# A change to a kernel

A Trainium2 kernel in raw Bass. Each change is traced through the code before it is run; then its result is given, and at the end why.

## The inputs

From the reference program:

~~~python
D_MODEL = 1024
BATCH = 1
SEQ = 256
DEPTH = 1
MEM_LEN = 256
D_MIX = D_MODEL
SSD_DIM = D_MIX // 2
SSD_HEAD_DIM = 64
SSD_HEADS = SSD_DIM // SSD_HEAD_DIM
SSD_GROUPS = 2
SSD_STATE = 64
CONV_K = 4
CHUNK = 128
SB_DIM = D_MIX - SSD_DIM
SB_HEAD_DIM = 64
SB_HEADS = SB_DIM // SB_HEAD_DIM
Q_BLOCK = 128
XA_HEADS = 4
XA_HEAD_DIM = 128
XA_DIM = XA_HEADS * XA_HEAD_DIM
D_FF = 4 * D_MODEL
EPS = 1e-5
GN = SSD_GROUPS * SSD_STATE
CONV_DIM = SSD_DIM + 2 * GN
IN_DIM = SSD_DIM + CONV_DIM + SSD_HEADS + 3 * SB_DIM
DEPTH_2 = 2
N_MIXERS = 2
N_CONV_LAYERS = (DEPTH_2 + N_MIXERS - 1) // N_MIXERS
N_NSA_LAYERS = DEPTH_2 // N_MIXERS
CONV_WIDTH = 31
N_HEADS = 16
HEAD_DIM = 64
N_KV = 4
GROUP = N_HEADS // N_KV
ROT_DIM = HEAD_DIM // 4
ROPE_THETA = 500000.0
CMP_LEN = 32
CMP_STRIDE = 16
CMP_HIDDEN = 256
SEL_LEN = 64
SEL_TOPK = 16
WINDOW = 512
D_FF_2 = 2816
FFN_CONV_WIDTH = 3
EPS_2 = 1e-6
PROJ_SIZES = (N_HEADS * HEAD_DIM,) + (N_KV * HEAD_DIM,) * 6 + (3 * N_HEADS,)
def setup_inputs(seed=0):
    out = dict(first_inputs(seed))
    for name, value in second_inputs(seed + 1).items():
        if name != "x":
            out[name + "_2"] = value
    return out
def setup_inputs(seed=0):
    import zlib
    import numpy as np
    out = dict(_drawn_inputs(seed))
    spreads = {}
    factors = {'conv_b': 3.416,
     'ssd_norm_g': 4.237,
     'sb_norm_g': 4.076,
     'norm_xa_g': 8.0,
     'norm_mem_g': 8.0,
     'norm_ff_g': 3.09,
     'conv_b_pw1_2': 3.88,
     'conv_ln_b_2': 4.075,
     'nsa_q_norm_2': 8.0,
     'nsa_kc_norm_2': 8.0,
     'nsa_ks_norm_2': 8.0,
     'nsa_kw_norm_2': 8.0,
     'nsa_pe_k_2': 8.0,
     'ffn_b_dw_2': 4.377}
    for name, (base, spread) in spreads.items():
        noise = np.random.default_rng([zlib.crc32(name.encode()), seed]).standard_normal(out[name].shape)
        drawn = base * np.exp(spread * noise) if base else spread * noise
        out[name] = __import__('jax').numpy.asarray(drawn.astype(out[name].dtype))
    for name, factor in factors.items():
        out[name] = (out[name] * factor).astype(out[name].dtype)
    return out
~~~

## The kernel

This version passes the check below. Parts that the changes do not touch are left out, as marked.

~~~python
from contextlib import ExitStack
import numpy as np
import concourse.bass as bass
from concourse import mybir
P = 128
T = 256
TT = T // P
D = 1024
KD = D // P
CH = 1024
RAW = 6
SPL = 4
AHEAD = 3
SSD_TILES, SSD_HEADS, SB_HEADS = 4, 8, 8
XA_HEADS = 4
# ... lines 16 to 22 stand in the diff
F32 = mybir.dt.float32
F32R = mybir.dt.float32r
ALU = mybir.AluOpType
ACT = mybir.ActivationFunctionType
AX = mybir.AxisListType.X
LAYERS = [("xbc", 6), ("q", 4), ("k", 4), ("z", 4), ("v", 4), ("mem_k", 4), ("mem_v", 4), ("w_out", 8),
          ("xq", 4), ("xo", 4), ("ff", 2 * FF_TILES), ("pw1", 16), ("pw2", 8), ("ffn0", 3 * UP_TILES),
          ("nsa_kc", 2), ("nsa_vc", 2), ("nsa_ks", 2), ("nsa_kw", 2), ("nsa_q", 2),
          ("ck_w1", 4), ("cv_w1", 4), ("nsa_q2", 6), ("nsa_v", 4), ("nsa_out", 8), ("ffn1", 3 * UP_TILES)]
START = {}
_n = 0
for _name, _count in LAYERS:
    START[_name] = _n
    _n += _count
# ... lines 37 to 43 stand in the diff
_n = 0
for _name, _count in VECTORS:
    VCOL[_name] = _n
    _n += _count
# ... lines 48 to 54 stand in the diff
    CCOL[_name] = _n
    _n += _count
N_CONST = _n
SMALLS = [("w_dt", 8 * 8), ("w_gate", 8 * 48), ("ck_w2", 2 * P), ("cv_w2", 2 * P)]
SCOL = {}
# ... lines 60 to 64 left out
NORMS = ["mix", "mem", "ssd", "sb", "xa", "ff", "final", "mix2_0", "ln", "ffn2_0", "mix2_1", "ffn2_1"]
# ... lines 66 to 73 left out
PREPS = ["mix", "xa", "ff", "mix2_0", "ffn2_0", "mix2_1", "ffn2_1"]
PREP = {n: i for i, n in enumerate(PREPS)}
GAIN = {"mix": "mix_g", "xa": "xa_g", "ff": "ff_g", "mix2_0": "mix2_g", "mix2_1": "mix2_g",
# ... lines 77 to 79 left out
SUMMED = ["xa", "ff", "ffn2_0", "ffn2_1"]
def program(nc, x_d, mem_d, stream_d, vec_d, const_d, small_d, out_d):
    stack = ExitStack()
    with stack:
# ... lines 84 to 86 left out
        def sem(name):
            if name not in sems:
                sems[name] = stack.enter_context(nc.semaphore(name))
            return sems[name]
# ... lines 91 to 98 left out
        VEC = sb("VEC", [P, N_VEC])
# ... lines 100 to 108 left out
        def group(specs):
            inner = ExitStack()
            got = {n: sb(n, s, dt, inner) for n, s, dt in specs}
            inner.close()
            return got
        A = group([("XP", [P, 6, T + 4], F32), ("CV", [P, 6, T], F32), ("XB", [P, 6, T], F32),
# ... lines 115 to 129 left out
        XC = MEM[:, 4:8, :].rearrange("p k t -> p (k t)").rearrange("p (a n) -> p a n", a=2)
        XCD = CV[:, 4:6, :].rearrange("p k t -> p (k t)")
        CBM, ACL, DS, DSX = (A[n] for n in ("CBM", "ACL", "DS", "DSX"))
        ST = SQ[:, 7]
        SBE = MEM[:, 0:4, :].rearrange("p k t -> p (k t)").rearrange("p (a n) -> p a n", a=2)
# ... lines 135 to 144 stand in the diff
        GU, UH, UL, TA, APD, CA, SA, VA = (C[n] for n in ("GU", "UH", "UL", "TA", "AP_", "CA", "SA", "VA"))
        E = group([("HS", [P, 6, 2, T], F32),
                   ("QN", [P, 8, T], F32), ("QP", [P, 8, T], F32), ("KN", [P, 2, T], F32), ("KR", [P, 4, T], F32),
                   ("KCV", [P, 4, T], F32), ("CBUF", [P, 2, 4, T], F32),
                   ("NV", [P, TT, 512], F32), ("GT", [P, TT, 48], F32), ("RSN", [P, TT], F32),
# ... lines 150 to 156 left out
        big = stack.enter_context(nc.psum_tensor("big", [P, 4, 512], F32))
# ... lines 158 to 164 left out
        dve_chain, act_chain, pool_chain = sem("dve_chain"), sem("act_chain"), sem("pool_chain")
        def vec(name, i=0):
            return VEC[:, VCOL[name] + i:VCOL[name] + i + 1]
        def gain(name, k):
            return vec(GAIN[name], 8 * int(name[-1]) + k if name[-2] == "_" else k)
        def x_count(name, k):
            return 8 * (PREP[name] - 1) + k + 1
        def con(name, a=0, b=None):
            w = dict(CONSTS)[name]
            return CON[:, CCOL[name] + a:CCOL[name] + (w if b is None else b)]
# ... lines 175 to 179 left out
        for name, count in [("xbc", 6), ("q", 4), ("k", 4), ("z", 4), ("v", 2), ("mem_k", 4), ("mem_v", 2),
                            ("w_out", 8), ("xq", 4), ("xo", 8), ("ff", FF_TILES), ("pw1", 16), ("pw2", 8),
# ... lines 182 to 185 left out
        def ff_up(j):
            return START["ff"] + (0 if j == 0 else 2 * j - 1)
        def ff_down(j):
            return START["ff"] + (2 * j + 2 if j < FF_TILES - 1 else 2 * FF_TILES - 1)
        class Chain:
            def __init__(self, eng, sem_):
                self.eng, self.sem, self.base, self.k, self.turn, self.per = eng, sem_, 0, 0, None, 0
            def add(self, ins):
                self.k += 1
                ins.then_inc(self.sem, 1)
                return self.value()
# ... lines 197 to 199 left out
            def link(self, ins):
                self.eng.wait_ge(self.sem, self.add(ins))
# ... lines 202 to 210 left out
        class Splitter:
# ... lines 212 to 217 left out
            def in_loop(self, turn, per_turn, cs):
                self.one(turn, per_turn, cs)
# ... lines 220 to 223 left out
        XSTAT = DSX[:, :].rearrange("p (s a t) -> p s a t", s=3, a=2)
# ... lines 225 to 267 left out
        def pe_nsa(pe, tile, token_part, three, rstd_columns, chunk_ready, acc_ready):
            def head_sums(n):
# ... lines 270 to 273 left out
                pe.matmul(mis[:, 0, 0:w], con("block_ones"), SH[:, n % 2, 0:w], start=True, stop=True,
                          skip_group_check=True).then_inc(sem("hn_ps"), 1)
            def rotate(n):
# ... lines 277 to 280 left out
                pe.matmul(mis[:, 1, 0:T], con("rope"), x, start=True, stop=True,
# ... lines 282 to 309 left out
            def turn_hidden():
                pe.wait_ge(sem("h1t_done"), 2)
                for i in range(4):
                    ins = pe.transpose(big[:, 0, P * i:P * i + 60], H1T[0:60, i // 2, P * (i % 2):P * (i % 2) + P],
                                       con("ident")[0:60, 0:60])
# ... lines 315 to 358 left out
            def scores(i):
# ... lines 360 to 363 left out
                for q, o, n in ((slice(P, T), 0, T), (slice(0, P), T, P)):
                    for e in range(2):
                        h = slice(64 * e, 64 * e + 64)
# ... lines 367 to 372 left out
            def turn(i):
# ... lines 374 to 376 left out
                for e in range(2):
                    for b in range(3):
                        c = (b + 1) % 3
                        ins = pe.transpose(mis[:, e, c * P:c * P + P], PP(i)[:, e, b * P:b * P + P], con("ident"))
                ins.then_inc(sem("at_t"), 1)
            def outputs(i):
                j, br = i // 2, i % 2
                o = acc[:, j % 2, 0:T]
                if br == 0:
                    q = slice(32 * (j % 4), 32 * (j % 4) + 32)
# ... lines 387 to 399 left out
            def turn_compressed():
                pe.wait_ge(acc_free, TILE["nsa_out"])
                pe.wait_ge(sem("pc_done"), 1)
                for s_ in range(2):
                    for tt in range(TT):
                        ins = pe.transpose(acc[:, 1, s_ * T + tt * P:s_ * T + tt * P + P],
                                           PC.rearrange("p (t j) n -> p t (j n)", t=2)[:, tt, s_ * P:s_ * P + P],
                                           con("ident"))
# ... lines 408 to 417 left out
        def act_nsa(act, ch, sp, rstd):
# ... lines 419 to 444 left out
            def z_high(kv):
                act.wait_ge(sem("zf_done"), kv + 1)
                act.activation(ZH[:, kv], ZF[:, kv], ACT.Copy).then_inc(sem("zh_done"), 1)
# ... lines 448 to 478 left out
            for i in range(STEPS + 5):
                if i < STEPS:
# ... lines 481 to 483 left out
                    for e in range(2):
                        for tt, (a, b) in ((1, (0, T)), (0, (T, P + T))):
                            ins = act.activation(PP(i)[:, e, a:b], big[:, 2 * (i % 2) + e, a:b], ACT.Exp,
                                                 bias=RM3[:, i % 3, e, 2 - 2 * tt:3 - 2 * tt],
# ... lines 488 to 491 left out
                if i == 2:
                    act.wait_ge(sem("pct_ps"), 1)
                    act.activation(PCT.rearrange("p s t -> p (s t)"), acc[:, 1, :], ACT.Copy).then_inc(sem("pct_done"), 1)
                if i >= 6 and i % 2 == 0:
                    j = (i - 6) // 2
                    act.wait_ge(sem("at_o"), 2 * j + 2)
                    act.activation(YH[:, j], acc[:, j % 2, 0:T], ACT.Copy).then_inc(yh_ready, 1)
        def dve_nsa(dve, ch, sp, used, scaled, rstd_done):
# ... lines 500 to 502 left out
            dve.tensor_copy(NCR[:, :, :], con("neg_causal").unsqueeze(1).broadcast_to([P, 2, P])).then_inc(
# ... lines 504 to 514 left out
            def rotated(n):
# ... lines 516 to 519 left out
                link(dve.tensor_tensor(T1[:, n % 2], x, con("cos"), ALU.mult))
                dve.wait_ge(sem("rope_ps"), n + 1)
                dve.tensor_tensor(T2[:, n % 2], mis[:, 1, 0:T], con("sin"), ALU.mult).then_inc(sem("hrot_read"), 1)
                if n < 4:
                    dve.wait_ge(sem("hrot_read"), n + 1)
                    dve.tensor_tensor(KR[:, n], T1[:, n % 2], T2[:, n % 2], ALU.add).then_inc(sem("kr_done"), 1)
            def positions(kv):
# ... lines 527 to 533 left out
                dve.wait_ge(dve_chain, last)
# ... lines 535 to 545 left out
            def hidden_turned():
# ... lines 547 to 556 left out
                dve.wait_ge(dve_chain, last)
                dve.sem_inc(sem("hrep_done"), 1)
            def compressed():
# ... lines 560 to 562 left out
                dve.tensor_tensor(VB[:, :, :], big[:, 1, 0:T].rearrange("p (s d) -> p s d", s=2),
                                  con("v_mask").unsqueeze(1).broadcast_to([P, 2, P]), ALU.mult).then_inc(sem("vb_done"), 1)
# ... lines 565 to 649 left out
        def pool_nsa(pool):
# ... lines 651 to 655 left out
            for n in range(4, NORMED):
                pool.wait_ge(sem("hrot_read"), n + 1)
                pool.tensor_tensor(QP[:, n - 4], T1[:, n % 2], T2[:, n % 2], ALU.add).then_inc(sem("hp_done"), 1)
            for i in range(STEPS):
# ... lines 660 to 665 left out
                for c, n, tt in ((0, 2, 1), (2, 1, 0)):
                    pool.tensor_tensor(g[:, :, c:c + n], inverse[:, :, tt:tt + 1].broadcast_to([P, 2, n]),
                                       gate[:, :, tt:tt + 1].broadcast_to([P, 2, n]), ALU.mult).then_inc(sem("at_rg"), 1)
# ... lines 669 to 674 left out
        def _(sp):
            sp.dma_start(VEC[:], vec_d).then_inc(sem("vec_loaded"), 16)
# ... lines 677 to 702 left out
        def _(pe):
# ... lines 704 to 726 left out
            def rstd_columns(out, name):
                pe.wait_ge(rstd_ready, NORM[name] + 1)
                for tt in range(TT):
                    ins = pe.matmul(out[:, tt:tt + 1], RS[:, tt * P:tt * P + P], con("ident", 0, 1), start=True, stop=True,
                                    skip_group_check=True)
                ins.then_inc(sem("rst_ps"), 1)
            def tile(c, t, hi, lo, base=None, slot=None, bank=None, first=False, norm=None):
# ... lines 734 to 736 left out
                if not first:
# ... lines 738 to 746 left out
            def token_part(c0, t0, hi, lo, i, halves=range(2)):
                if i == 0 and 0 in halves:
# ... lines 749 to 751 left out
                if 0 in halves:
                    chunk_ready(c)
                for k in halves:
# ... lines 755 to 762 left out
                if 1 in halves:
# ... lines 764 to 775 left out
            for j in range(6):
                c = START["xbc"] + j
                tile(c, j, XH, XL, base=xl0 if j == 0 else None, first=j < 2, norm="mix" if j == 0 else None)
# ... lines 779 to 797 left out
            for c in range(TT):
                for j in range(4):
                    ins = pe.transpose(big[:, c, j * P:j * P + P], XB[:, j, c * P:c * P + P], con("ident"))
                ins.then_inc(sem("xs_ps"), 1)
            for c in range(TT):
                for g in range(2):
                    h = slice(64 * g, 64 * g + 64)
# ... lines 805 to 807 left out
            pe.transpose(big[:, 3, 256:384], XB[:, 4, 0:P], con("ident")).then_inc(sem("bt_ps"), 1)
# ... lines 809 to 811 left out
            for c in range(TT):
                pe.matmul(mis[:, 1, 32 + 8 * c:40 + 8 * c], con("tri"), AN[:, c, :], start=True, stop=True,
# ... lines 814 to 818 left out
            for c in range(TT):
                for h in range(8):
                    ins = pe.matmul(big[:, 2 * c + h // 4, (h % 4) * P:(h % 4 + 1) * P], ABC[:, c, h, :], con("tri"),
# ... lines 822 to 840 left out
            def within(c, h):
                p = h // 2
                half = slice(64 * (h % 2), 64 * (h % 2) + 64)
# ... lines 844 to 846 left out
            def carried(h):
                p, gs = h // 2, slice(64 * (h // 4), 64 * (h // 4) + 64)
                half = slice(64 * (h % 2), 64 * (h % 2) + 64)
# ... lines 850 to 863 left out
            def later(h):
                pe.wait_ge(sem("sb_sp"), h + 1)
                z, s = big[:, h % 2, :], SBP[:, h % 2, :]
                pe.matmul(z[:, 0:T], con("neg_upto"), s[:, 0:T], start=False, stop=True, skip_group_check=True)
                pe.matmul(z[:, P:T], con("neg_ones"), s[:, T:T + P], start=False, stop=True, skip_group_check=True)
                pe.matmul(z[:, T:T + P], con("neg_upto"), s[:, T:T + P], start=False, stop=True,
                          skip_group_check=True).then_inc(sem("sb_c"), 1)
            def outputs(h):
                half, p = slice(64 * (h % 2), 64 * (h % 2) + 64), h // 2
# ... lines 873 to 879 left out
            for i in range(SB_HEADS + 2):
# ... lines 881 to 884 left out
                if i < SB_HEADS - 2:
                    token_part(START["mem_v"], TILE["mem_v"], YH, YL, i // 2 + 1, halves=[i % 2])
# ... lines 887 to 903 left out
            def xa_turn(h):
# ... lines 905 to 907 left out
                for m in range(2):
                    for tt in range(TT):
                        ins = pe.transpose(big[:, 2, m * T + tt * P:m * T + tt * P + P],
                                           SEG_P(h)[:, tt, m * P:m * P + P], con("ident"))
# ... lines 912 to 942 left out
            def wide(c, slot, us, first, last):
                chunk_ready(c)
                for m in range(KD):
                    o = big[:, m // 2, (m % 2) * T:(m % 2) * T + T]
                    ins = three(o, slot, m * P, UH[:, us], UL[:, us], first and m % 2 == 0, last)
# ... lines 948 to 951 left out
            C0, T0 = START["ff"], TILE["ff"]
            tile(C0, T0, XH, XL, base=(xl_ready, 8 * PREP["ff"]))
            summed_squares("ff")
# ... lines 955 to 971 left out
            sum_squares("final")
            acc_ready(TILE["pw1"])
            idle_passes(TILE["pw1"], 11)
            def gated(j):
# ... lines 976 to 996 stand in the diff
                return pe.matmul(mis[:, 1, 0:T], ONES[:, :], CX[:, j], start=j == 0, stop=j == KD - 1,
# ... lines 998 to 1011 stand in the diff
            acc_ready(TILE["pw2"])
            idle_passes(TILE["pw2"], 18)
            for j in range(KD):
                tile(START["pw2"] + j, TILE["pw2"] + j, YH, YL, base=(yl_ready, Y_BASE["pw2"]) if j == 0 else None)
            def ffn(i):
# ... lines 1017 to 1021 left out
                def step(c, tl, uc, cs, ts, us, first):
                    tile(c, tl, XH, XL, slot=cs % SPL, bank=ts % 2)
                    tile(c + 1, tl + 1, XH, XL, slot=(cs + 1) % SPL, bank=(ts + 1) % 2)
                    pe.wait_ge(u_low, uc)
                    wide(c + 2, (cs + 2) % SPL, us % 2, first, False)
                for t, js in turns_of_up(pe):
                    cs, ts, us = C0 + 3 * js - 1, T0 + 2 * js, base_u + js
                    step(plus(t, 12, cs), plus(t, 8, ts), plus(t, 4, us), cs, ts, js - 1, js == 1)
# ... lines 1030 to 1039 left out
        def _(act):
            ch = Chain(act, act_chain)
            link = ch.link
            def high(turn, per, cs):
                act.wait_ge(raw_loaded[cs % RAW], plus(turn, 16 * per // RAW, 16 * (cs // RAW + 1)))
                if cs >= SPL:
                    act.wait_ge(w_used, plus(turn, per, cs - SPL + 1))
                act.activation(WH[:, cs % SPL], WR[:, cs % RAW], ACT.Copy).then_inc(w_high, 1)
            sp = Splitter(high)
            def prep_one(name, k):
# ... lines 1050 to 1053 left out
                act.activation(XH[:, k], X[:, k], ACT.Copy, scale=gain(name, k)).then_inc(xh_ready, 1)
# ... lines 1055 to 1058 left out
            def rstd(name, out):
                act.wait_ge(nps_ready, NORM[name] + 1)
                e = EPS[:, int(NORM[name] > NORM["final"]):int(NORM[name] > NORM["final"]) + 1]
                link(act.activation(LNV[:, :], mis[:, 0, 0:T], ACT.Ln, bias=e, scale=1.0 / NORM_DIM.get(name, D)))
                act.activation(out[:, :], LNV[:, :], ACT.Exp, scale=-0.5).then_inc(rstd_ready, 1)
            def y_high(stage, k):
                act.wait_ge(gy_ready, GY_BASE[stage] + k + 1)
                act.activation(YH[:, k], GY[:, k], ACT.Copy).then_inc(yh_ready, 1)
# ... lines 1067 to 1073 left out
            link(act.activation(EAL[:, :], VEC[:, VCOL["a_log"]:VCOL["a_log"] + 8], ACT.Exp))
# ... lines 1075 to 1094 left out
            act.activation(DTE[:, :, :], DTE[:, :, :], ACT.Ln, bias=1.0).then_inc(sem("dte_done"), 1)
# ... lines 1096 to 1105 left out
            def sb_soft(h):
# ... lines 1107 to 1110 left out
                act.activation(e, e, ACT.Ln, bias=1.0).then_inc(sem("sb_ln"), 1)
# ... lines 1112 to 1140 left out
            def xa_exp(h):
                act.wait_ge(sem("xa_nm"), h + 1)
                for tt in range(TT):
                    ch.add(act.activation(SEG_P(h)[:, tt, :], big[:, h % 2, tt * T:tt * T + T], ACT.Exp,
                                          bias=XSTAT[:, 0, h % 2, tt:tt + 1], accum_out=XSTAT[:, 1, h % 2, tt:tt + 1]))
                act.wait_ge(act_chain, ch.value())
                act.sem_inc(sem("xa_p"), 1)
            for i in range(XA_HEADS + 3):
# ... lines 1149 to 1152 left out
                if 2 <= i <= XA_HEADS + 1:
                    h = i - 2
                    act.wait_ge(sem("xa_t"), h + 1)
                    act.activation(XPT(h).rearrange("p m t -> p (m t)"), big[:, 2, :],
                                   ACT.Copy).then_inc(sem("xa_pt"), 1)
                if i >= 3:
                    h = i - 3
                    act.wait_ge(sem("xa_o"), h + 1)
                    act.activation(YH[:, h], XO(h), ACT.Copy).then_inc(yh_ready, 1)
            for i in range(4):
                sp.to(START["xo"] + i + 1 + AHEAD)
                prep_one("ff", 2 * i)
                prep_one("ff", 2 * i + 1)
            gu_ready, u_high = sem("gu_ready"), sem("u_high")
            def u_split(turn, per, us):
                act.wait_ge(gu_ready, plus(turn, per, us + 1))
                act.activation(UH[:, us % 2], GU[:, us % 2], ACT.Copy).then_inc(u_high, 1)
            C0 = START["ff"]
            sp.to(C0 + 1 + AHEAD)
            rstd("ff", RS)
# ... lines 1173 to 1185 left out
                sp.to(C0 + 2 * j + 1 + AHEAD)
            sp.to(START["pw1"] + AHEAD)
            for k in range(KD):
                if k % 2 == 0:
                    act.wait_ge(sem("x_res"), k // 2 + 1)
# ... lines 1191 to 1200 stand in the diff
            for j in range(8):
                sp.to(C0 + 2 * j + 1 + AHEAD)
                act.wait_ge(acc_free, TILE["pw1"] + 2 * j + 1)
# ... lines 1204 to 1212 stand in the diff
                act.activation(SQ[:, k], CX[:, k], ACT.Square).then_inc(sq_ready, 1)
            rstd("ln", RS2)
            for k in range(KD):
                act.wait_ge(gy_ready, GY_BASE["pw2"] + k + 1)
                silu = ch.add(act.activation(GY[:, k], GY[:, k], ACT.Silu, bias=vec("ln_b", k), scale=vec("ln_g", k)))
                if k >= 1:
                    act.wait_ge(act_chain, silu - 1)
                    act.activation(YH[:, k - 1], GY[:, k - 1], ACT.Copy).then_inc(yh_ready, 1)
            act.wait_ge(act_chain, silu)
            act.activation(YH[:, KD - 1], GY[:, KD - 1], ACT.Copy).then_inc(yh_ready, 1)
# ... lines 1223 to 1225 left out
            def ffn(i):
# ... lines 1227 to 1237 left out
                for t, js in turns_of_up(act):
                    cs = C0 + 3 * js - 1
                    if isinstance(t, int):
                        sp.to(cs + 2 + AHEAD)
                        silu(0, js)
                        u_split(0, 0, base_u + js)
                        sp.to(cs + 3 + AHEAD)
                    else:
                        sp.in_loop(t, 12, cs + 3)
                        sp.in_loop(t, 12, cs + 4)
                        silu(t, js)
                        u_split(t, 4, base_u + js)
                        sp.in_loop(t, 12, cs + 5)
# ... lines 1251 to 1255 left out
            act_nsa(act, ch, sp, rstd)
# ... lines 1257 to 1261 left out
        def _(dve):
            ch = Chain(dve, dve_chain)
            link = ch.link
            def low(turn, per, cs):
                dve.wait_ge(w_high, plus(turn, per, cs + 1))
                dve.tensor_tensor(WL[:, cs % SPL], WR[:, cs % RAW], WH[:, cs % SPL].bitcast(F32),
# ... lines 1268 to 1281 left out
            def add_square(name, k, before=[0]):
# ... lines 1283 to 1285 left out
                if k > 1:
                    dve.wait_ge(dve_chain, before[0])
                ins = dve.tensor_tensor(SSUM[:, :], SQ[:, 0] if k == 1 else SSUM[:, :], SQ[:, k], ALU.add)
                if k < KD - 1:
                    before[0] = ch.add(ins)
                else:
                    ins.then_inc(sem("ssum_ready"), 1)
            def residual(ts, k, name):
                dve.tensor_tensor(X[:, k], acc[:, ts % 2, 0:T], X[:, k], ALU.add).then_inc(x_ready, 1)
# ... lines 1295 to 1311 left out
            def conv_in(j):
                x = lambda i: XP[:, j, i:i + T]
                w = lambda i: vec("conv_w", 4 * j + i)
                link(dve.tensor_scalar(CV[:, j], x(0), w(0), vec("conv_b", j), ALU.mult, ALU.add))
                for i in range(1, 4):
                    ins = dve.scalar_tensor_tensor(CV[:, j], x(i), w(i), CV[:, j], ALU.mult, ALU.add)
# ... lines 1318 to 1333 left out
            for j in range(4):
                sp.to(START["k"] + j + 1 + AHEAD)
                used(START["k"] + j)
                for e in range(2):
                    h = slice(64 * e, 64 * e + 64)
                    ins = dve.tensor_tensor(KT[h, e, j], acc[h, (TILE["k"] + j) % 2, 0:T], RS[h, :], ALU.mult)
                ins.then_inc(acc_free, 1)
                for k in (2 * j, 2 * j + 1):
                    dve.scalar_tensor_tensor(GY[:, k], MEM[:, k], vec("mem_g", k), RS2[:, :], ALU.mult,
# ... lines 1343 to 1356 left out
            for tt in range(TT):
                ins = dve.scalar_tensor_tensor(DTR[:, tt], mis[:, 1, tt * 8:tt * 8 + 8], RST[:, tt:tt + 1],
                                               VEC[:, VCOL["dt_bias"]:VCOL["dt_bias"] + 8], ALU.mult, ALU.add)
# ... lines 1360 to 1364 left out
            link(dve.scalar_tensor_tensor(DT[:, :, :], DTR[:, :, :], 0.0, DTE[:, :, :], ALU.max, ALU.add))
            link(dve.scalar_tensor_tensor(AN[:, :, :], DT[:, :, :], -1.0,
                                          EAL[:, :].unsqueeze(1).broadcast_to([P, TT, 8]), ALU.mult, ALU.mult))
            dve.sem_inc(sem("an_done"), 1)
            dve.tensor_copy(ABC.rearrange("p c h l -> p (c h) l"),
                            AN.rearrange("p c h -> p (c h)").unsqueeze(2).broadcast_to([P, 16, P])).then_inc(
# ... lines 1371 to 1376 left out
            for c in range(TT):
                dve.wait_ge(sem("xs_ps"), c + 1)
                link(dve.tensor_tensor(XC[:, c].rearrange("p (h d) -> p h d", h=8),
                                       big[:, c, :].rearrange("p (h d) -> p h d", h=8),
                                       DT[:, c, :].unsqueeze(2).broadcast_to([P, 8, 64]), ALU.mult))
# ... lines 1382 to 1384 left out
            dve.tensor_tensor(CBM.rearrange("p (c g) s -> p g c s", c=2),
                              big[:, 2:4, 0:T].rearrange("p g (c s) -> p g c s", c=2),
                              con("tri").unsqueeze(1).unsqueeze(1).broadcast_to([P, 2, 2, P]),
# ... lines 1388 to 1394 left out
            dve.tensor_tensor(XCD[:, :].rearrange("p (h d) -> p h d", h=8), XC[:, 0].rearrange("p (h d) -> p h d", h=8),
                              DS[:, :].unsqueeze(2).broadcast_to([P, 8, 64]), ALU.mult).then_inc(sem("xcd_done"), 1)
# ... lines 1397 to 1403 left out
            for c in range(TT):
                mem_key(2 + c)
                dve.wait_ge(sem("seg_exp"), c + 1)
                dve.tensor_tensor(MM[c].rearrange("p (g e) l -> p g e l", g=2),
                                  SEG[c].rearrange("p (g e) l -> p g e l", g=2),
                                  CBM[:, 2 * c:2 * c + 2, :].unsqueeze(2).broadcast_to([P, 2, 4, P]),
                                  ALU.mult).then_inc(sem("mm_done"), 1)
            for g in range(2):
                gs = slice(64 * g, 64 * g + 64)
                link(dve.tensor_tensor(CE[gs, :, :], XB[gs, 5, P:T].unsqueeze(1).broadcast_to([64, 4, P]),
# ... lines 1414 to 1418 left out
            strict = con("strict").unsqueeze(1).broadcast_to([P, 2, P])
            def softplus(h):
                dve.wait_ge(sem("sb_ln"), h + 1)
                s = SBP[:, h % 2, :]
                link(dve.scalar_tensor_tensor(s[:, 0:384], big[:, h % 2, 0:384], 0.0, SBE[:, h % 2, 0:384],
                                              ALU.max, ALU.add))
# ... lines 1425 to 1428 left out
            for p in range(4):
                link(dve.scalar_tensor_tensor(XP[:, p, 0:T], XB[:, p], vec("d_skip", p),
                                              big[:, 2 + p // 2, (p % 2) * T:(p % 2) * T + T], ALU.mult, ALU.add))
# ... lines 1432 to 1447 left out
            for i in range(SB_HEADS + 1):
# ... lines 1449 to 1461 left out
                if i == 5:
                    rstd_done("ssd")
                    for k in range(4):
                        dve.scalar_tensor_tensor(GY[:, k], YS(k), vec("ssd_g", k), RS2[:, :], ALU.mult,
# ... lines 1466 to 1468 left out
            for k in range(4):
                dve.scalar_tensor_tensor(GY[:, 4 + k], OS[:, k], vec("sb_g", k), RS2[:, :], ALU.mult,
# ... lines 1471 to 1476 left out
            for i in range(XA_HEADS + 3):
                if 2 <= i <= XA_HEADS + 1:
# ... lines 1479 to 1481 left out
                    dve.tensor_tensor(SEG_P(h), SEG_P(h), XSTAT[:, 2, h % 2, :].unsqueeze(2).broadcast_to([P, TT, T]),
# ... lines 1483 to 1500 left out
            for i in range(4):
                dve.wait_ge(sem("xo_half"), i + 1)
                residual(TILE["xo"] + 2 * i, 2 * i, "ff")
                sp.to(START["xo"] + i + 1 + AHEAD)
                used(START["xo"] + i)
                residual(TILE["xo"] + 2 * i + 1, 2 * i + 1, "ff")
                after_residual(2 * i, "ff")
                after_residual(2 * i + 1, "ff")
            gu_ready, u_low = sem("gu_ready"), sem("u_low")
            def hidden(turn, per, js):
                ts = TILE["ff"] + js
# ... lines 1512 to 1516 left out
            C0 = START["ff"]
            sp.to(C0 + 1 + AHEAD)
            rstd_done("ff")
# ... lines 1520 to 1536 left out
            sp.to(START["pw1"] + AHEAD)
            def add_wide(c, layer, ready, count=1, norm=None):
                for b in range(4):
# ... lines 1540 to 1544 left out
                    dve.tensor_tensor(x, big[:, b, :], x, ALU.add).then_inc(ready, count)
# ... lines 1546 to 1552 left out
            rstd_done("final")
            for k in range(KD):
                dve.scalar_tensor_tensor(X[:, k], X[:, k], vec("final_g", k), RS2[:, :], ALU.mult,
                                         ALU.mult).then_inc(x_ready, 1)
                if k > 0:
# ... lines 1558 to 1563 stand in the diff
                used(START["pw1"] + 2 * j)
                scaled(SG[:, j % 2], TILE["pw1"] + 2 * j, wait=False)
                sp.to(START["pw1"] + 2 * j + 1 + AHEAD)
            def value_half(j):
                sp.to(START["pw1"] + 2 * j + 2 + AHEAD)
                used(START["pw1"] + 2 * j + 1)
                scaled(AT[:, j % 2], TILE["pw1"] + 2 * j + 1, wait=False)
# ... lines 1571 to 1618 stand in the diff
                dve.tensor_tensor(CX[:, k], CX[:, k], MU[:, :], ALU.subtract).then_inc(sem("cx_centred"), 1)
            rstd_done("ln")
            for k in range(KD):
                dve.tensor_tensor(GY[:, k], CX[:, k], RS2[:, :], ALU.mult).then_inc(gy_ready, 1)
            for j in range(KD):
                used(START["pw2"] + j)
                t = TILE["pw2"] + j
                dve.scalar_tensor_tensor(X[:, j], acc[:, t % 2, 0:T], vec("b_pw2", j), X[:, j], ALU.add,
                                         ALU.add).then_inc(x_ready, 1)
                after_residual(j, "ffn2_0")
                sp.to(START["pw2"] + j + 1 + AHEAD)
            def ffn(i):
                C0, T0 = START[f"ffn{i}"], TILE[f"ffn{i}"]
                base_u, base_s = FF_TILES + i * UP_TILES, i * UP_TILES
                def step(turn, js, ca):
                    def w(q):
                        col = VCOL["fconv"] + 4 * (i * UP_TILES + js) + q
                        return VEC[:, col:col + 1] if isinstance(turn, int) else VEC[:, bass.ds(turn * 16 + col, 1)]
# ... lines 1637 to 1644 left out
                    ch.link(dve.tensor_scalar(CA[:, s], APD[:, s, 0:T], w(0), w(3), ALU.mult, ALU.add))
                    ch.link(dve.scalar_tensor_tensor(CA[:, s], APD[:, s, 1:1 + T], w(1), CA[:, s], ALU.mult, ALU.add))
                    dve.scalar_tensor_tensor(CA[:, s], APD[:, s, 2:2 + T], w(2), CA[:, s], ALU.mult,
                                             ALU.add).then_inc(sem("fconv_done"), 1)
# ... lines 1649 to 1664 left out
                for t, js in turns_of_up(dve, ch, 8):
# ... lines 1666 to 1675 left out
            dve_nsa(dve, ch, sp, used, scaled, rstd_done)
            for j in range(KD):
                used(START["nsa_out"] + j)
                residual(TILE["nsa_out"] + j, j, "ffn2_1")
                after_residual(j, "ffn2_1")
                sp.to(START["nsa_out"] + j + 1 + AHEAD)
            dve.memset(APD[:, :, 0:2], 0.0)
            ffn(1)
# ... lines 1684 to 1692 stand in the diff
                    pool.tensor_scalar(G[:, k], X[:, k], gain(name, k), None, ALU.mult).then_inc(sem("g_ready"), 1)
            def y_low(stage, k):
                pool.wait_ge(yh_ready, Y_BASE[stage] + k + 1)
                pool.tensor_tensor(YL[:, k], GY[:, k], YH[:, k].bitcast(F32), ALU.subtract).then_inc(yl_ready, 1)
            def u_low_part(turn, per, us):
# ... lines 1698 to 1708 left out
            for j in range(FF_TILES):
                u_low_part(0, 0, j)
                if 18 <= j < 26:
                    diagonals(j - 18)
# ... lines 1713 to 1723 left out
def _features(v, n):
    return np.ascontiguousarray(v).reshape(n, P).T
def _outer(w, tiles):
    k = w.shape[0] // P
    return w.reshape(k, P, tiles, P).transpose(2, 1, 0, 3).reshape(tiles, P, k * P)
def _token(w):
    return w.reshape(4, 2, P, 512).transpose(0, 2, 1, 3).reshape(4, P, CH)
def _rows(w):
    return w.reshape(-1, P, CH)
def _constants():
    i = np.arange(P)
    f = np.float32
    rope = np.zeros((P, P), f)
# ... lines 1737 to 1741 left out
    inv = (500000.0 ** (-np.arange(half, dtype=f) * (2.0 / 16))).astype(f)
    ang = (np.arange(T, dtype=f)[:, None] * inv[None, :]).astype(f)
    cos, sin = np.ones((P, T), f), np.zeros((P, T), f)
    for b in (0, 64):
        for d in range(16):
            cos[b + d], sin[b + d] = np.cos(ang[:, d % 8]), np.sin(ang[:, d % 8])
    end = np.arange(16) * 16 + 31
    t = np.arange(T).reshape(TT, P).T
    ok = (end[None, None, :] <= t[:, :, None]) & (np.arange(16) < N_CMP)[None, None, :]
    parts = {
        "ident": np.eye(P), "neg_ones": -np.ones((P, P)),
        "neg_upto": -(i[:, None] >= i[None, :]).astype(f), "tri": (i[:, None] <= i[None, :]),
        "strict": (i[:, None] < i[None, :]), "block_ones": (i[:, None] // 64 == i[None, :] // 64),
# ... lines 1755 to 1761 stand in the diff
    import concourse.bacc as bacc
    from concourse.bass_utils import run_bass_kernel_spmd
    a = {k: np.asarray(v) for k, v in inputs.items()}
    w_in = a["w_in"][0]
    z, xbc, dt, q, k, v = np.split(w_in, [512, 1280, 1288, 1800, 2312], axis=1)
# ... lines 1767 to 1773 stand in the diff
        up, down = _outer(w1, FF_TILES), _rows(w2)
        steps = [up[0:1]]
        for j in range(1, FF_TILES):
            steps += [up[j:j + 1], down[j - 1:j]]
        return np.concatenate(steps + [down[FF_TILES - 1:]])
    def ffn(w_up, w_down):
        up, down = _outer(w_up, 2 * UP_TILES), _rows(w_down)
# ... lines 1781 to 1783 left out
        return np.concatenate(steps + [down[UP_TILES - 1:]])
    def cmp_w1(w):
        return w.reshape(4, 4, P, 256).transpose(0, 2, 1, 3).reshape(4, P, CH)
    values = np.stack([nsa[4].reshape(D, 4, 64), nsa[6].reshape(D, 4, 64)], axis=2).reshape(D, 512)
    queries = _outer(nsa[0][:, heads], 8)
# ... lines 1789 to 1795 stand in the diff
              _outer(a["nsa_w_out_2"][0][heads], 8), ffn(a["ffn_w_up_2"][1], a["ffn_w_down_2"][1])]
# ... lines 1797 to 1802 stand in the diff
    fconv = np.concatenate([np.concatenate([a["ffn_w_dw_2"][i], a["ffn_b_dw_2"][i][None]]) for i in range(2)])
    fconv = np.concatenate([taps(fconv[4 * i:4 * i + 4], UP_TILES) for i in range(2)], axis=1)
    columns = {
        "mix_g": _features(a["norm_mix_g"][0], 8), "conv_w": taps(a["conv_w"][0], 6), "conv_b": _features(a["conv_b"][0], 6),
        "d_skip": _features(np.repeat(a["d_skip"][0], 64), 4), "ssd_g": _features(a["ssd_norm_g"][0], 4),
        "sb_g": _features(a["sb_norm_g"][0], 4), "xa_g": _features(a["norm_xa_g"][0], 8),
        "mem_g": _features(a["norm_mem_g"][0], 8), "ff_g": _features(a["norm_ff_g"][0], 8),
# ... lines 1810 to 1817 stand in the diff
        "dt_bias": np.tile(a["dt_bias"], (P, 1)), "a_log": np.tile(a["a_log"], (P, 1)),
    }
    vectors = np.concatenate([columns[n] for n, _ in VECTORS], axis=1)
    def by_tile(w):
        k = w.shape[0] // P
        return w.reshape(k, P, -1).transpose(1, 0, 2).reshape(P, -1)
    gate_cols = np.concatenate([nsa[7][:, 3 * h:3 * h + 3] for h in order], axis=1)
    smalls = np.concatenate([by_tile(dt), by_tile(gate_cols), by_tile(np.tile(a["nsa_ck_w2_2"][0], (1, 2))),
                             by_tile(np.tile(a["nsa_cv_w2_2"][0], (1, 2)))], axis=1)
    def feature_major(x):
        return x[0].T.reshape(KD, P, T).transpose(1, 0, 2)
    arrays = {"x_t": feature_major(a["x"]), "mem_t": feature_major(a["mem"]), "weights": stream, "vectors": vectors,
              "constants": _constants(), "small_weights": smalls}
    arrays = {n: np.ascontiguousarray(x) for n, x in arrays.items()}
# ... lines 1832 to 1837 left out
    return np.ascontiguousarray(got.transpose(1, 0, 2).reshape(D, T).T).reshape(1, T, D)
~~~

## The check

Each version is built for the chip and then run in the instruction-level simulator with its race detector on. The run must end, and the outputs must be finite and agree with the reference within bounds. A version can fail by a data race, a semaphore race, a deadlock, NaN or inf, wrong values, a read of memory that it has not written, or a refusal by the build. The simulator fills memory that was never written with NaN and refuses most reads of bytes that still belong to an earlier tile.

## Change 1, to the kernel above

~~~diff
--- before.py
+++ after.py
@@ -16,7 +16,9 @@
 FF_TILES = 4096 // P
 UP_TILES = 2816 // P
 CONV_W = 31
-PE_TAPS = 18
+QUADS = (CONV_W + 3) // 4
+STACKED = T + 4 * (QUADS - 1)
+UPS = 4
 N_CMP = (T - 32) // 16 + 1
 EPS1, EPS2 = 1e-5, 1e-6
 MASKED = -float(2 ** 100)
@@ -37,7 +39,7 @@
 N_CHUNKS = _n
 VECTORS = [("mix_g", 8), ("conv_w", 24), ("conv_b", 6), ("d_skip", 4), ("ssd_g", 4), ("sb_g", 4), ("xa_g", 8),
            ("mem_g", 8), ("ff_g", 8), ("final_g", 8), ("mix2_g", 16), ("ffn2_g", 16), ("b_pw1", 16),
-           ("w_dw", 8 * CONV_W), ("b_dw", 8), ("ln_g", 8), ("ln_b", 8), ("b_pw2", 8),
+           ("w_dw", 8 * 4 * QUADS), ("b_dw", 8), ("ln_g", 8), ("ln_b", 8), ("b_pw2", 8),
            ("q_g", 1), ("kc_g", 1), ("ks_g", 1), ("kw_g", 1), ("fconv", 2 * UP_TILES * 4),
            ("pe_k", 16), ("pe_v", 16), ("dt_bias", 8), ("a_log", 8)]
 VCOL = {}
@@ -48,7 +50,7 @@
 N_VEC = _n
 CONSTS = [("ident", 128), ("neg_ones", 128), ("neg_upto", 128), ("tri", 128), ("strict", 128),
           ("block_ones", 128), ("rope", 128), ("neg_causal", 128), ("cmp_neg", 32), ("cmp_01", 32),
-          ("v_mask", 128), ("ident2", 64), ("cos", T), ("sin", T)]
+          ("v_mask", 128), ("ident4", 32), ("cos", T), ("sin", T)]
 CCOL = {}
 _n = 0
 for _name, _count in CONSTS:
@@ -135,10 +137,10 @@
         SBP = MEM[:, 4:8, :].rearrange("p k t -> p (k t)").rearrange("p (a n) -> p a n", a=2)
         SBW = CV[:, 0:4, :].rearrange("p k t -> p (k t)").rearrange("p (a n) -> p a n", a=2)
         OS = QT
-        B = group([("SG", [P, 2, T], F32), ("AT", [P, 2, T], F32), ("UP", [P, KD, T + CONV_W - 1], F32),
-                   ("CX", [P, KD, T], F32), ("CD", [P, 2, 2, 2, T], F32), ("MU", [P, T], F32),
-                   ("DG", [P, 4, PE_TAPS, 2, 64], F32)])
-        SG, AT, UPAD, CX, CD, MU, DG = (B[n] for n in ("SG", "AT", "UP", "CX", "CD", "MU", "DG"))
+        B = group([("SG", [P, 2, T], F32), ("AT", [P, 2, T], F32), ("UP", [P, UPS, STACKED + 4], F32),
+                   ("CX", [P, KD, T], F32), ("MU", [P, T], F32), ("STK", [P, UPS, 4, STACKED], F32),
+                   ("DG", [P, KD, 4 * QUADS, 32], F32)])
+        SG, AT, UPAD, CX, MU, STK, DG = (B[n] for n in ("SG", "AT", "UP", "CX", "MU", "STK", "DG"))
         C = group([("GU", [P, 2, T], F32), ("UH", [P, 2, T], F32R), ("UL", [P, 2, T], F32R),
                    ("TA", [P, 2, T], F32), ("AP_", [P, 2, T + 2], F32), ("CA", [P, 2, T], F32),
                    ("SA", [P, 2, T], F32), ("VA", [P, 2, T], F32)])
@@ -976,21 +978,16 @@
                 for i in (2 * j, 2 * j + 1):
                     tile(START["pw1"] + i, TILE["pw1"] + i, XH, XL, base=(xl_ready, 8 * PREP["mix2_0"]) if i == 0 else None,
                          norm="mix2_0" if i == 0 else None)
-            def taps(p):
-                pe.wait_ge(sem("up_ready"), 2 * p + 2)
-                pe.wait_ge(sem("diagonals"), 2 * p + 2)
-                if p >= 2:
-                    pe.wait_ge(sem("cx_whole"), 2 * p - 2)
-                halves = [(r, c, slice(64 * r, 64 * r + 64), slice(64 * c, 64 * c + 64)) for r in range(2) for c in range(2)]
-                for i in range(PE_TAPS):
-                    for r, c, rs, cs in halves:
-                        pe.matmul(big[cs, 2 * (p % 2) + r, 0:T], DG[rs, p, i, c, :], UPAD[rs, 2 * p + c, i:i + T],
-                                  start=i == 0, stop=False, skip_group_check=True)
-                pe.wait_ge(sem("part_done"), 4 * p + 4)
-                for a in range(2):
-                    for r, c, rs, cs in halves:
-                        ins = pe.matmul(big[cs, 2 * (p % 2) + r, 0:T], con("ident2")[rs], CD[rs, p % 2, c, a],
-                                        start=False, stop=a == 1, skip_group_check=True)
+            def taps(j):
+                pe.wait_ge(sem("stacked"), 64 * (j + 1))
+                pe.wait_ge(sem("diagonals"), j + 1)
+                if j >= 4:
+                    pe.wait_ge(sem("cx_whole"), j - 3)
+                for m in range(QUADS):
+                    for g in range(4):
+                        ins = pe.matmul(big[32 * g:32 * g + 32, j % 4, 0:T], DG[:, j, g * QUADS + m, :],
+                                        STK[:, j % UPS, g, 4 * m:4 * m + T], start=m == 0, stop=m == QUADS - 1,
+                                        skip_group_check=True)
                 ins.then_inc(sem("taps_ps"), 1)
             def sum_features(j):
                 pe.wait_ge(sem("cx_whole"), j + 1)
@@ -998,14 +995,12 @@
                                  skip_group_check=True)
             gated(0)
             gated(1)
-            for p in range(4):
-                if p < 3:
-                    gated(2 * p + 2)
-                    gated(2 * p + 3)
-                taps(p)
-                if p >= 1:
-                    sum_features(2 * p - 2)
-                    sum_features(2 * p - 1)
+            for j in range(KD):
+                if j + 2 < KD:
+                    gated(j + 2)
+                taps(j)
+                if j >= 2:
+                    sum_features(j - 2)
             sum_features(KD - 2)
             sum_features(KD - 1).then_inc(sem("mean_ps"), 1)
             sum_squares("ln")
@@ -1191,10 +1186,17 @@
                 act.activation(SQ[:, k], X[:, k], ACT.Square).then_inc(sq_ready, 1)
             rstd("final", RS2)
             prep("mix2_0")
-            def conv_out(p):
-                act.wait_ge(sem("taps_ps"), p + 1)
-                for r in range(2):
-                    act.activation(CX[:, 2 * p + r], big[:, 2 * (p % 2) + r, 0:T], ACT.Copy).then_inc(sem("cx_whole"), 1)
+            def conv_out(j):
+                act.wait_ge(sem("taps_ps"), j + 1)
+                act.activation(CX[:, j], big[:, j % 4, 0:T], ACT.Identity, bias=vec("b_dw", j)).then_inc(sem("cx_whole"), 1)
+            def stack_shifts(j):
+                act.wait_ge(sem("up_ready"), j + 1)
+                if j >= UPS:
+                    act.wait_ge(sem("taps_ps"), j - UPS + 1)
+                for g in range(4):
+                    x = UPAD[32 * g:32 * g + 32, j % UPS, 0:STACKED]
+                    shifts = bass.AP(x.tensor, x.offset, [list(x.ap[0]), [1, 4], [1, STACKED]])
+                    act.dma_start(STK[:, j % UPS, g, :], shifts).then_inc(sem("stacked"), 16)
             C0 = START["pw1"]
             sp.to(C0 + 1 + AHEAD)
             rstd("mix2_0", RS)
@@ -1204,9 +1206,11 @@
                 act.activation(SG[:, j % 2], SG[:, j % 2], ACT.Sigmoid,
                                bias=vec("b_pw1", 2 * j)).then_inc(sem("gate_done"), 1)
                 sp.to(C0 + 2 * j + 2 + AHEAD)
-                if j % 2 == 1 and j >= 3:
-                    conv_out((j - 3) // 2)
-            conv_out(3)
+                stack_shifts(j)
+                if j >= 3:
+                    conv_out(j - 3)
+            for j in range(KD - 3, KD):
+                conv_out(j)
             act.preload_act_table_set("natural_log_exp_and_others")
             for k in range(KD):
                 act.wait_ge(sem("cx_centred"), k + 1)
@@ -1558,6 +1562,7 @@
                     x_low("mix2_0", k - 1)
             x_low("mix2_0", KD - 1)
             dve.memset(UPAD[:, :, 0:CONV_W - 1], 0.0)
+            dve.memset(UPAD[:, :, CONV_W - 1 + T:], 0.0)
             sp.to(START["pw1"] + 1 + AHEAD)
             rstd_done("mix2_0")
             def gate_half(j):
@@ -1571,48 +1576,14 @@
             def gated(j):
                 dve.wait_ge(acc_free, TILE["pw1"] + 2 * j + 2)
                 dve.wait_ge(sem("gate_done"), j + 1)
-                dve.scalar_tensor_tensor(UPAD[:, j, CONV_W - 1:], AT[:, j % 2], vec("b_pw1", 2 * j + 1), SG[:, j % 2],
+                if j >= UPS:
+                    dve.wait_ge(sem("stacked"), 64 * (j - UPS + 1))
+                dve.scalar_tensor_tensor(UPAD[:, j % UPS, CONV_W - 1:CONV_W - 1 + T], AT[:, j % 2], vec("b_pw1", 2 * j + 1), SG[:, j % 2],
                                          ALU.add, ALU.mult).then_inc(sem("up_ready"), 1)
-            own = CONV_W - PE_TAPS
-            tapped = [0, 0]
-            def taps(p, first, stop):
-                for m in range(first, stop):
-                    c, n = m // own, m % own
-                    j, i = 2 * p + c, PE_TAPS + m % own
-                    x, w, o = UPAD[:, j, i:i + T], vec("w_dw", CONV_W * j + i), CD[:, p % 2, c, n % 2]
-                    if n == 0:
-                        dve.wait_ge(sem("up_ready"), j + 1)
-                        if p >= 2:
-                            dve.wait_ge(sem("taps_ps"), p - 1)
-                        tapped[0] = ch.add(dve.tensor_scalar(o, x, w, vec("b_dw", j), ALU.mult, ALU.add))
-                    elif n == 1:
-                        tapped[1] = ch.add(dve.tensor_scalar(o, x, w, None, ALU.mult))
-                    else:
-                        dve.wait_ge(dve_chain, tapped[n % 2])
-                        ins = dve.scalar_tensor_tensor(o, x, w, o, ALU.mult, ALU.add)
-                        if n < own - 2:
-                            tapped[n % 2] = ch.add(ins)
-                        else:
-                            ins.then_inc(sem("part_done"), 1)
-            for p in range(5):
-                if p < 4:
-                    gate_half(2 * p)
-                if p >= 1:
-                    taps(p - 1, 0, 3)
-                if p < 4:
-                    value_half(2 * p)
-                    gated(2 * p)
-                if p >= 1:
-                    taps(p - 1, 3, 6)
-                if p < 4:
-                    gate_half(2 * p + 1)
-                if p >= 1:
-                    taps(p - 1, 6, 9)
-                if p < 4:
-                    value_half(2 * p + 1)
-                    gated(2 * p + 1)
-                if p >= 1:
-                    taps(p - 1, 9, 2 * own)
+            for j in range(8):
+                gate_half(j)
+                value_half(j)
+                gated(j)
             dve.wait_ge(sem("mean_ps"), 1)
             link(dve.tensor_scalar(MU[:, :], mis[:, 1, 0:T], 1.0 / D, None, ALU.mult))
             for k in range(KD):
@@ -1684,9 +1655,9 @@
         @block.gpsimd
         def _(pool):
             def diagonals(j):
-                w = VEC[:, VCOL["w_dw"] + CONV_W * j:VCOL["w_dw"] + CONV_W * j + PE_TAPS]
-                pool.tensor_tensor(DG[:, j // 2, :, j % 2, :], con("ident2").unsqueeze(1).broadcast_to([P, PE_TAPS, 64]),
-                                   w.unsqueeze(2).broadcast_to([P, PE_TAPS, 64]), ALU.mult).then_inc(sem("diagonals"), 1)
+                w = VEC[:, VCOL["w_dw"] + 4 * QUADS * j:VCOL["w_dw"] + 4 * QUADS * (j + 1)]
+                pool.tensor_tensor(DG[:, j], con("ident4").unsqueeze(1).broadcast_to([P, 4 * QUADS, 32]),
+                                   w.unsqueeze(2).broadcast_to([P, 4 * QUADS, 32]), ALU.mult).then_inc(sem("diagonals"), 1)
             def scaled_x(name):
                 pool.wait_ge(xl_ready, 8 * PREP[name] + 8)
                 for k in range(KD):
@@ -1755,7 +1726,7 @@
         "rope": rope, "neg_causal": np.where(i[None, :] <= i[:, None], 0.0, MASKED),
         "cmp_neg": np.where(ok, 0.0, MASKED).reshape(P, 32), "cmp_01": ok.reshape(P, 32),
         "v_mask": ((i[:, None] % 32) // 16 == i[None, :] // 64) & (i[:, None] % 16 < N_CMP),
-        "ident2": np.concatenate([np.eye(64), np.eye(64)]), "cos": cos, "sin": sin,
+        "ident4": np.repeat(np.eye(32), 4, axis=0), "cos": cos, "sin": sin,
     }
     return np.concatenate([np.asarray(parts[n], f) for n, _ in CONSTS], axis=1)
 def kernel(**inputs):
@@ -1767,7 +1738,6 @@
     nsa = np.split(a["nsa_w_in_2"][0], list(np.cumsum([1024] + [256] * 6)), axis=1)
     order = [h for s in range(2) for i in range(4) for h in (8 * s + i, 8 * s + 4 + i)]
     heads = np.concatenate([np.arange(64 * h, 64 * h + 64) for h in order])
-    conv_out = np.array([P * (2 * p + c) + 64 * r + i for p in range(4) for r in range(2) for c in range(2) for i in range(64)])
     pw1 = a["conv_w_pw1_2"][0]
     gate_then_a = np.concatenate([np.arange(P) + c for j in range(8) for c in (1024 + P * j, P * j)])
     def ff(w1, w2):
@@ -1789,7 +1759,7 @@
     stream = [_outer(xbc, 6), _outer(q, 4), _outer(k, 4), _outer(z, 4), _token(v), _outer(a["w_xk"][0], 4),
               _token(a["w_xv"][0]), _outer(a["w_out"][0], 8), _outer(a["w_xq"][0], 4),
               _outer(a["w_xo"][0], 8).reshape(4, 2, P, 512).transpose(0, 2, 1, 3).reshape(4, P, CH),
-              ff(a["w_ff1"][0], a["w_ff2"][0]), _outer(pw1[:, gate_then_a], 16), _outer(a["conv_w_pw2_2"][0][conv_out], 8),
+              ff(a["w_ff1"][0], a["w_ff2"][0]), _outer(pw1[:, gate_then_a], 16), _outer(a["conv_w_pw2_2"][0], 8),
               ffn(a["ffn_w_up_2"][0], a["ffn_w_down_2"][0]),
               _outer(nsa[1], 2), _outer(nsa[2], 2), _outer(nsa[3], 2), _outer(nsa[5], 2), queries[:2],
               cmp_w1(a["nsa_ck_w1_2"][0]), cmp_w1(a["nsa_cv_w1_2"][0]), queries[2:], _token(values),
@@ -1797,6 +1767,9 @@
     stream = np.concatenate(stream)
     def taps(w, tiles):
         return w.reshape(w.shape[0], tiles, P).transpose(2, 1, 0).reshape(P, -1)
+    def stacked(w):
+        w = np.concatenate([w, np.zeros((4 * QUADS - CONV_W, D), w.dtype)]).reshape(QUADS, 4, 8, 4, 32)
+        return w.transpose(4, 1, 2, 3, 0).reshape(P, -1)
     def pairs(pe):
         return pe.reshape(16, P).T
     twice = lambda g: np.tile(g.reshape(64, 1), (2, 1))
@@ -1810,8 +1783,8 @@
         "final_g": _features(a["final_g"], 8), "mix2_g": _features(a["mix_norm_g_2"].reshape(-1), 16),
         "ffn2_g": _features(a["ffn_norm_g_2"].reshape(-1), 16),
         "b_pw1": _features(a["conv_b_pw1_2"][0][gate_then_a], 16),
-        "w_dw": taps(a["conv_w_dw_2"][0], 8), "b_dw": _features(a["conv_b_dw_2"][0], 8),
-        "ln_g": _features(a["conv_ln_g_2"][0][conv_out], 8), "ln_b": _features(a["conv_ln_b_2"][0][conv_out], 8),
+        "w_dw": stacked(a["conv_w_dw_2"][0]), "b_dw": _features(a["conv_b_dw_2"][0], 8),
+        "ln_g": _features(a["conv_ln_g_2"][0], 8), "ln_b": _features(a["conv_ln_b_2"][0], 8),
         "b_pw2": _features(a["conv_b_pw2_2"][0], 8), "q_g": twice(a["nsa_q_norm_2"][0]), "kc_g": twice(a["nsa_kc_norm_2"][0]),
         "ks_g": twice(a["nsa_ks_norm_2"][0]), "kw_g": twice(a["nsa_kw_norm_2"][0]), "fconv": fconv,
         "pe_k": pairs(a["nsa_pe_k_2"][0]), "pe_v": pairs(a["nsa_pe_v_2"][0]),
~~~

### Trace

1. Hunks in order.
 - Constants: `PE_TAPS` goes; `QUADS` = (31+3)//4 = 8, `STACKED` = 256+28 = 284, `UPS` = 4.
 - `VECTORS`: `w_dw` goes from 248 to 256 columns. `CONSTS`: `ident2` (64) becomes `ident4` (32).
 - Group B: `UP` is [P,4,288], `CD` goes, `STK` is [P,4,4,284], `DG` is [P,8,32,32].
 - PE: `taps(j)` per feature tile, bank `big[:, j % 4]`, sems `stacked`, `diagonals`, `cx_whole`, `taps_ps`; the driver loop is per j.
 - ACT: `conv_out(j)` adds the bias; `stack_shifts(j)` issues four DMAs on `stacked`; loop tail altered.
 - DVE: second memset of `UPAD`, slot reuse wait on `stacked`, own taps and `part_done` removed.
 - Pool: `diagonals(j)` in the new layout.
 - Host: `ident4`, `stacked(w)`, permutation `conv_out` removed from pw2, `ln_g` and `ln_b`.

2. Space. B before: 2048+2048+9152+8192+8192+1024+36864 = 67520 B. B now: 2048+2048+4608+8192+1024+18176+32768 = 68864 B, a growth of 1344 B. `VEC` gains 32 B and `CON` loses 128 B. The full total cannot be formed from the printed lines, and the growth is small.

3. Do early writes to `DG` hit C? Pool writes `DG` during ff j=18..25, while C's `GU`, `UH`, `UL` are live. If the groups start at one address, C spans 7·2048+2064 = 16400 B. `DG` starts at 2048+2048+4608+8192+1024+18176 = 36096. They are disjoint. `UPAD` (4096..8704) does lie over `UL`, but its memset follows the `final` norm, which needs all ff results. Closed by `rstd_done("final")`.

4. Host layout. `stacked` pads 31 taps to 32 and reshapes to (m=8, s=4, j=8, g=4, c=32); transpose (4,1,2,3,0) puts row 4c+s and column 32j+8g+m. Pool reads columns 32j..32j+31 and multiplies by `ident4`, whose row 4c+s has its one at column c. So `DG[4c+s, j, 8g+m, c]` holds tap 4m+s of feature 128j+32g+c. PE uses `g * QUADS + m`, which agrees.

5. DMA layout and bounds. The source is 32 partitions from 32g, then `[1, 4]`, then `[1, STACKED]`: c, s, x. In element order this is destination row 4c+s, and `STK[4c+s, ., g, x] = UPAD[32g+c, ., s+x]`. The matmul reads columns 4m..4m+255, so it forms the sum of w[4m+s]·UPAD[c, t+4m+s], the convolution. The last source column is 3+283 = 286 in a 288-wide row. Columns 0..29 and 286..287 are memset, and 30..285 are written by `gated`; every byte is initialised. Only dim 0 steps partitions, as the Trainium skill requires for DMA. The source may repeat elements; the destination names each once. The source has shape [32,4,284] and the destination [128,284], equal element counts; the code does not show whether the builder insists on equal shapes.

6. Engine legality. fp32 to fp32 from ACT is a plain HWDGE copy with no cast. Each DMA moves 128 rows, and the short runs are far below 65,535 descriptors per engine. The matmul has K=128, M=32, N=256, with output partitions 32g; the four column positions 0/32/64/96 are legal. `start=m == 0` occurs once per bank and quadrant. The Trainium skill's PSUM page says clearing is per bank × quadrant, so group g=1 does not clear g=0. The interleaved accumulations are sound.

7. PSUM reuse. `taps(4)` returns to bank 0 after `cx_whole` >= 1, meaning `conv_out(0)` has read it. `taps(7)` waits for 4, which is `conv_out(3)`. ACT increments `cx_whole` in order. Bank reuse closes.

8. Are removed waits missed? `part_done` had its reader in the old PE `taps` and goes with it. `up_ready` is now read by ACT, and PE inherits it through the DMA. `diagonals` reaches j+1 with one increment per j, so PE's wait matches. The bias formerly in `CD` is now in the `Identity` activation, once per tile.

9. Deadlock test. At PE j=0: `gated(2)`, `taps(0)`. `taps(0)` needs `stack_shifts(0)`, which needs `up_ready` 1, from DVE's `gated(0)`, after tiles 0 and 1. At PE j=2: `gated(4)`, `taps(2)`, `sum_features(0)` needs `conv_out(0)`. ACT does that at its j=3 after `stack_shifts(3)`, which needs `up_ready` 4 and tiles 6 and 7; PE did those in `gated(3)`. At PE j=5, `sum_features(3)` needs ACT's j=6, hence tile 13, from `gated(6)`, done at PE j=4. At PE j=7, `sum_features(5)` is served by ACT's tail. DVE's `gated(4)` needs `stacked` 64, issued at ACT's j=0. No cycle appears.

10. Slot reuse by intended counts. `stack_shifts(4)` waits `taps_ps` >= 1 before overwriting `STK` slot 0; that is correct. `gated(4)` waits `stacked` >= 64 before overwriting `UPAD` slot 0; that is right only if 64 means the four DMAs of j=0 have finished.

11. Does 64 mean that? Each `act.dma_start(...).then_inc(sem("stacked"), 16)` adds 16, four per j, all on one semaphore. PE waits `stacked` >= `64 * (j + 1)`. If only j=0's DMAs had been issued, 64 would be exact. `stack_shifts(1)` is gated solely by `up_ready` >= 2; its `taps_ps` wait applies only for j >= 4. `up_ready` 2 comes from DVE's `gated(1)`, for which PE's tiles are issued before `taps(0)`. DVE's `gated(1)` has no `stacked` wait. Nothing makes the issue of DMAs 4..7 wait for the completion of DMAs 0..3.

12. Could a later ACT wait supply the order? ACT at j=0,1,2 runs no `conv_out`; the first is in the j=3 trip, after `stack_shifts(3)`. So sixteen DMAs, total 256, can be in flight while PE waits for 64. The same happens later: `stack_shifts(4)` requires only `taps(0)`, so the DMAs of j=1..3 may still be open.

13. Does queue order rescue it? The Trainium skill's DMA page says completion is not FIFO per issuing engine, that each of up to 16 engines posts its own +1, and that two in-flight DMAs sharing one semaphore let a wait pass before the earlier has landed. Here 64 may be made of, say, 60 increments of j=0 and 4 of j=1. PE would then read `STK[:, 0]` partly unlanded, and DVE's `gated(4)` could overwrite `UPAD` slot 0 under an unfinished read. In contrast the weight stream keys `raw_loaded[cs % RAW]` by slot. This suspicion stays open and becomes the finding.

14. Remaining reads. `CX` is written in natural feature order, and pw2, `ln_g` and `ln_b` have lost the permutation together, so the values agree. `Identity` precedes the explicit table preload; the Trainium skill says identity is filler in every set.

15. Weighing. Arithmetic, bounds, banks and progress all close. The fault is the shared `stacked` semaphore with unordered DMA groups: the wait for 64 can be met by different increments. It exists from the first pair, j=0 and j=1, whatever the timing. A data race on `STK` is its consequence and ranks second; a refusal over the DMA shape is a lesser possibility. The forecast is a semaphore race at PE's `pe.wait_ge(sem("stacked"), 64 * (j + 1))`.

Verdict before the run: it fails with a semaphore race (chance of passing: 21 in 100).

### Result

The version failed with a semaphore race.

~~~text
SemaphoreRace: PE (I-2587) waits for semaphore $169 stacked >= 64, which can be met by Activation (I-7026) (incremented it to 16), Activation (I-7027) (incremented it to 32), Activation (I-7028) (incremented it to 48), Activation (I-7029) (incremented it to 64) and also by Activation (I-7027) (incremented it to 32), Activation (I-7028) (incremented it to 48), Activation (I-7029) (incremented it to 64), Activation (I-7039) (incremented it to 80): on hardware the wait may pass after either.
~~~

## Trying a fix

Steps 11 to 13 found this. PE's `stacked >= 64` for `taps(0)` should need I-7026 to I-7029; I-7039, likely the first DMA of `stack_shifts(1)`, can replace I-7026. DVE's wait in `gated` shares the slip. Each slot needs its own semaphore.

~~~diff
--- before.py
+++ after.py
@@ -980,5 +980,5 @@
                          norm="mix2_0" if i == 0 else None)
             def taps(j):
-                pe.wait_ge(sem("stacked"), 64 * (j + 1))
+                pe.wait_ge(sem(f"stacked{j % UPS}"), 64 * (j // UPS + 1))
                 pe.wait_ge(sem("diagonals"), j + 1)
                 if j >= 4:
@@ -1197,5 +1197,5 @@
                     x = UPAD[32 * g:32 * g + 32, j % UPS, 0:STACKED]
                     shifts = bass.AP(x.tensor, x.offset, [list(x.ap[0]), [1, 4], [1, STACKED]])
-                    act.dma_start(STK[:, j % UPS, g, :], shifts).then_inc(sem("stacked"), 16)
+                    act.dma_start(STK[:, j % UPS, g, :], shifts).then_inc(sem(f"stacked{j % UPS}"), 16)
             C0 = START["pw1"]
             sp.to(C0 + 1 + AHEAD)
@@ -1578,5 +1578,5 @@
                 dve.wait_ge(sem("gate_done"), j + 1)
                 if j >= UPS:
-                    dve.wait_ge(sem("stacked"), 64 * (j - UPS + 1))
+                    dve.wait_ge(sem(f"stacked{j % UPS}"), 64 * (j // UPS))
                 dve.scalar_tensor_tensor(UPAD[:, j % UPS, CONV_W - 1:CONV_W - 1 + T], AT[:, j % 2], vec("b_pw1", 2 * j + 1), SG[:, j % 2],
                                          ALU.add, ALU.mult).then_inc(sem("up_ready"), 1)
~~~

Slot 0 reaches 64 only through the four DMAs of j=0. Those of j=4 follow `taps_ps` 1 and `up_ready` 5, hence both the PE and DVE waits for 64; the other slots behave alike. PE waits for 64, then 128, and DVE for 64. Three more semaphores are taken, with `part_done` gone, so the limit is a small risk. A memory race or wrong values that the first fault hid remain the larger risk. Chance of passing: 80 in 100.

The patched version passed the check.

The run confirms that the shared count was the fault and that nothing behind it fails the check; the patched version was not run on a chip. The patch cures the fault and keeps the stacked layout and the overlap of the DMAs of different tiles. It adds three semaphores net. No run tested the three hunks apart. The try's "Each slot needs its own semaphore" is stricter than the code asks: PE issues the tiles of `gated(j + 3)` after the wait of `taps(j)`, so only the DMAs of a tile and of the next two must be counted apart. One semaphore per slot does that. DVE's `gated(4)` also needs tiles that PE issues after the waits of `taps(0)` and `taps(1)`, so with PE's waits mended its own wait adds no order; it must still name a count that the DMAs of its slot raise.

## Why change 1 failed

The rule is in the message and in the Trainium skill's DMA page: DMAs in flight on one semaphore can fill each other's count. Before the change no DMA stood here: PE read `UPAD` directly after `up_ready`, which DVE's compute instructions raise in order. The skill page reports stale partitions on trn2 from this pattern. No chip run is shown.

The trace in hindsight. The forecast was right; steps 11 and 13 decided it. Step 12 is false in "So sixteen DMAs, total 256, can be in flight while PE waits for 64": `gated(3)` stands after `taps(0)` on PE, so while PE waits for 64 only the DMAs of j=0, 1 and 2 can be issued, twelve of them, total 192. Its "`stack_shifts(4)` requires only `taps(0)`" is false too: it also waits for `up_ready` >= 5, and PE issues the tiles of `gated(4)` after `taps(1)`. But the wait of `taps(1)` for 128 has the same weakness, so those DMAs may still be open. The first pair is untouched. Step 5's doubt about the DMA's source and destination shapes is settled: the same call passes in the patched version. Step 2 left the full total open; the passing build shows that the allocation fits. The data race on `STK` that step 15 ranked second has the same cause, and the patched version shows none.

To carry over. When a change issues DMAs for several buffer slots on one counting semaphore, check for each wait that every increment it does not count is ordered after the wait, or after the increments that it counts. Where neither holds, count those DMAs on different semaphores, for instance one per slot, and make the same check for the reuse of each slot.
